# A change to a kernel

A Trainium2 kernel in Tile. Each change is traced through the code before it is run; then its result is given, and at the end why.

## The inputs

From the reference program:

~~~python
D_MODEL = 1024
BATCH = 1
SEQ = 2048
DEPTH = 1
CHUNK = 64
D_SSM = D_MODEL // 2
SSM_GROUP = 16
N_SSM_GROUPS = D_SSM // SSM_GROUP
SSM_STATE = 64
D_RWKV = D_MODEL // 2
RWKV_HEAD = 64
N_RWKV_HEADS = D_RWKV // RWKV_HEAD
DECAY_LORA = 64
AAA_LORA = 64
GATE_LORA = 128
D_RWKV_IN = 3 * D_RWKV + GATE_LORA + DECAY_LORA + AAA_LORA
D_IN = D_SSM + D_RWKV_IN + 2 * D_MODEL
D_FF = 4 * D_MODEL
RMS_EPS = 1e-6
GN_EPS = 64e-5
L2_EPS = 1e-12
MIN_NEG_REAL = -1e-4
kernel_name = "hybrid_s5_rwkv7_gated_block"
_first_inputs = setup_inputs
_narrow_inputs = setup_inputs
~~~

The reference program's inputs, by name, type and shape:

~~~text
x: float32 [1, 2048, 1024]
norm1_g: float32 [1, 1024]
w_in: float32 [1, 1024, 4352]
lam_re: float32 [1, 32, 64]
lam_im: float32 [1, 32, 64]
log_dt: float32 [1, 32]
b_re: float32 [1, 32, 64, 16]
b_im: float32 [1, 32, 64, 16]
c_re: float32 [1, 32, 16, 64]
c_im: float32 [1, 32, 16, 64]
d_skip: float32 [1, 512]
w_glu: float32 [1, 512, 512]
b_glu: float32 [1, 512]
mu_rwkv: float32 [1, 1792]
w0: float32 [1, 512]
w2: float32 [1, 64, 512]
a0: float32 [1, 512]
a2: float32 [1, 64, 512]
g2: float32 [1, 128, 512]
k_k: float32 [1, 512]
k_a: float32 [1, 512]
r_k: float32 [1, 8, 64]
lnx_g: float32 [1, 512]
lnx_b: float32 [1, 512]
w_branch: float32 [1, 1024, 1024]
w_out: float32 [1, 1024, 1024]
norm2_g: float32 [1, 1024]
w_ff1: float32 [1, 1024, 4096]
w_ff2: float32 [1, 4096, 1024]
norm_f_g: float32 [1024]
~~~

## The kernel

This version passes the check below. Parts that the changes do not touch are left out, as marked.

~~~python
import math
from contextlib import ExitStack
import numpy as np
import concourse.bass as bass
import concourse.tile as tile
from concourse import mybir
from concourse._compat import with_exitstack
F32 = mybir.dt.float32
F32R = mybir.dt.float32r
U32 = mybir.dt.uint32
I32 = mybir.dt.int32
ACTF = mybir.ActivationFunctionType
ALU = mybir.AluOpType
PSUM = bass.MemoryType.PSUM
DRAM = bass.MemoryType.DRAM
S = 2048
DM = 1024
NK = DM // 128
WT = 512
NW = S // WT
KAPPA = math.exp(-0.5)
VEC = ["norm1_g", "mu_rwkv", "norm2_g", "b_glu", "w0", "a0", "k_k", "k_a", "r_k", "lnx_g", "lnx_b"]
VEC_N = {"norm1_g": 8, "mu_rwkv": 14, "norm2_g": 8}
VOFF = {}
# ... lines 25 to 28 left out
NVEC = _o
CST = [("ident", 128), ("r7", 16), ("bo", 128), ("bo64", 128), ("cent", 128), ("msi", 128),
       ("lvl", 320), ("i64", 64), ("rst", 512)]
COFF = {}
# ... lines 33 to 36 left out
NCST = _o
NCST_A = 144
def shape_constants():
    c = np.zeros((128, NCST), np.float32)
    def put(n, a):
        o, w = COFF[n]
        c[:, o:o + w] = a
# ... lines 44 to 58 left out
    put("rst", np.tile((np.arange(128) % 64 != 0).astype(np.float32), 4)[None, :])
    return np.concatenate([c, lv[0].astype(np.float32)], 1)
NCST_T = NCST + 64
def weave(main, *others, ratio=1):
    others = [g for g in others if g is not None]
    for _ in main:
        for _ in range(ratio):
            for g in list(others):
                if next(g, StopIteration) is StopIteration:
                    others.remove(g)
    for g in others:
        for _ in g:
            pass
def robin(*gens):
    gens = [g for g in gens if g is not None]
    live = [g for g in gens if not getattr(g, "side", False)]
    while live:
        for g in list(gens):
            if next(g, StopIteration) is StopIteration:
                gens.remove(g)
                if g in live:
                    live.remove(g)
class Side:
    side = True
    def __init__(self, g):
        self.g = g
    def __next__(self):
        return next(self.g)
    def __iter__(self):
        return self
class Late:
    def __init__(self, n=1):
        self.q, self.n = [], n
    def put(self, f):
        self.q.append(f)
        while len(self.q) > self.n:
            self.q.pop(0)()
    def flush(self):
        while self.q:
            self.q.pop(0)()
def mm3(nc, ps, wh, wl, xh, xl, start, stop):
    nc.tensor.matmul(ps, wh, xl, start=start, stop=False)
    nc.tensor.matmul(ps, wl, xh, start=False, stop=False)
    nc.tensor.matmul(ps, wh, xh, start=False, stop=stop)
class Net:
    pass
def split_const(x, n):
    parts = []
    for i in range(n):
        if i < n - 1:
            m, e = math.frexp(x)
            p = math.ldexp(round(m * 512), e - 9)
        else:
            p = x
        parts.append(p)
        x -= p
    return parts
def rms_scale(nc, pool, K, xt, name, sq):
    ss = pool.tile([128, 1], F32, tag="ss", name=f"ss{name}")
    nc.scalar.activation(sq, xt, ACTF.Square, accum_out=ss)
    rs = pool.tile([128, 1], F32, tag="rs", name=f"rs{name}")
    nc.gpsimd.tensor_scalar(rs, ss, 1.0 / DM, 1e-6, op0=ALU.mult, op1=ALU.add)
    rq = pool.tile([128, 1], F32, tag="rq", name=f"rq{name}")
    nc.gpsimd.tensor_tensor(rq, rs, K.mhalf, op=ALU.pow)
    return rq
def s5_stream(tc, nc, K, io, u_d, z_d, pool, ps):
    NP = 2
    st = pool.tile([128, 32], F32, name="lam")
    nc.sync.dma_start(st, io["lam"])
    ldt = pool.tile([128, 16], F32, name="ldt")
    for e in range(2):
        nc.sync.dma_start(ldt[64 * e:64 * e + 64, :], io["ldt"][e:e + 1, :].partition_broadcast(64))
    bc = pool.tile([128, 4, 16, 16], F32, name="bc")
    nc.sync.dma_start(bc, io["bc"])
    dsk = pool.tile([128, 512], F32, name="dsk")
    nc.sync.dma_start(dsk, io["dsk"].partition_broadcast(128))
    yield
    def t16(n):
        return pool.tile([128, 16], F32, name=n)
    V = nc.vector
# ... lines 139 to 141 left out
    MAGIC = 12582912.0
    en, er, ep, ex = t16("en"), t16("er"), t16("ep"), t16("ex")
    ei = [pool.tile([128, 16], I32, name=f"ei{i}") for i in range(2)]
# ... lines 145 to 148 left out
        V.tensor_scalar(en, en, MAGIC, None, op0=ALU.add)
        V.tensor_scalar(en, en, MAGIC, None, op0=ALU.subtract)
# ... lines 151 to 156 left out
        V.tensor_scalar(ep, ep, 1.0, None, op0=ALU.add)
        V.tensor_scalar(ex, en, -126.0, 127.0, op0=ALU.max, op1=ALU.min)
        V.tensor_tensor(en, en, ex, op=ALU.subtract)
# ... lines 160 to 167 left out
    V.tensor_tensor(al, lr, dt, op=ALU.mult)
    V.tensor_tensor(th, li, dt, op=ALU.mult)
# ... lines 170 to 172 left out
    V.tensor_scalar(kq, kq, MAGIC, None, op0=ALU.add)
    V.tensor_scalar(kq, kq, MAGIC, None, op0=ALU.subtract)
    cur = th
    for part in split_const(2.0 * math.pi, 4):
        V.scalar_tensor_tensor(r0, kq, -part, cur, op0=ALU.mult, op1=ALU.add)
        cur = r0
# ... lines 179 to 185 left out
    PW = pool.tile([128, 2, 9, 16], F32, name="PW")
    PR = pool.tile([128, 2, 9, 16], F32, name="PR")
    A8 = pool.tile([128, 2, 16, 16], F32, name="A8")
    NI = pool.tile([128, 2, 16, 16], F32, name="NI")
# ... lines 190 to 194 left out
    def cmul(orr, oi, ar, ai, br, bi):
        V.tensor_tensor(c1, ai, bi, op=ALU.mult)
        V.tensor_tensor(c2, ai, br, op=ALU.mult)
        V.tensor_tensor(orr, ar, br, op=ALU.mult)
        V.tensor_tensor(oi, ar, bi, op=ALU.mult)
        V.tensor_tensor(orr, orr, c1, op=ALU.subtract)
        V.tensor_tensor(oi, oi, c2, op=ALU.add)
# ... lines 202 to 213 left out
    V.tensor_tensor(den, lr, lr, op=ALU.mult)
    V.tensor_tensor(c1, li, li, op=ALU.mult)
    V.tensor_tensor(den, den, c1, op=ALU.add)
    V.reciprocal(den, den)
    V.tensor_scalar(xm1, PW[:, 0, 1, :], 1.0, None, op0=ALU.subtract)
    V.tensor_tensor(c1, xm1, lr, op=ALU.mult)
    V.tensor_tensor(c2, PW[:, 1, 1, :], li, op=ALU.mult)
    V.tensor_tensor(c1, c1, c2, op=ALU.add)
    V.tensor_tensor(qr, c1, den, op=ALU.mult)
    V.tensor_tensor(c1, PW[:, 1, 1, :], lr, op=ALU.mult)
    V.tensor_tensor(c2, xm1, li, op=ALU.mult)
    V.tensor_tensor(c1, c1, c2, op=ALU.subtract)
    V.tensor_tensor(qi, c1, den, op=ALU.mult)
    bb = pool.tile([128, 2, 16, 16], F32, name="bb")
    t256 = pool.tile([128, 16, 16], F32, tag="tg", name="t256")
# ... lines 229 to 236 left out
    CB = pool.tile([128, 2, NP, 2, 16], F32, name="CB")
    FB = pool.tile([128, 2, NP, 2, 8, 16], F32, name="FB")
    X = pool.tile([128, 2, NP, 257], F32, name="X")
    TZ = pool.tile([128, 8, 2 * NP, 16], F32, name="TZ")
# ... lines 241 to 245 left out
    def s5ps(n):
        return ps.tile([128, 512], F32, tag="s5", name=n)
    def prev_x(c0):
        return X[:, :, :, c0:c0 + 128]
    for q in range(16 // NP):
# ... lines 251 to 253 left out
        ut = pool.tile([128, 2, 8, fw], F32, tag="ut", name=f"ut{q}")
        for hf in range(2):
            nc.sync.dma_start(ut[:, hf], u_d.rearrange("(h c t) f -> h c t f", h=2, t=8)[hf, :, :, f0:f0 + fw])
        G = pool.tile([128, 2, NP, 8, 16], F32, tag="G", name=f"G{q}")
        tg = pool.tile([128, NP, 8, 16], F32, tag="tg", name=f"tg{q}")
        shp = [128, NP, 8, 16]
        def pw(a, i, lo):
            return a[:, i, lo:lo + 8, p0:p0 + NP].rearrange("p t g -> p g t").unsqueeze(3).to_broadcast(shp)
        def mb(a, i):
            return a[:, i, p0:p0 + NP, :].unsqueeze(2).to_broadcast(shp)
        V.tensor_tensor(G[:, 0], pw(PR, 0, 1), mb(bb, 0), op=ALU.mult)
        V.tensor_tensor(tg, pw(PR, 1, 1), mb(bb, 1), op=ALU.mult)
        V.tensor_tensor(G[:, 0], G[:, 0], tg, op=ALU.subtract)
        V.tensor_tensor(G[:, 1], pw(PR, 0, 1), mb(bb, 1), op=ALU.mult)
        V.tensor_tensor(tg, pw(PR, 1, 1), mb(bb, 0), op=ALU.mult)
# ... lines 269 to 273 left out
        F0 = pool.tile([128, 2, NP, 8, 16], F32, tag="F0", name=f"F0{q}")
        V.tensor_tensor(F0[:, 0], pw(PW, 0, 1), mb(bc, 2), op=ALU.mult)
        V.tensor_tensor(tg, pw(PW, 1, 1), mb(bc, 3), op=ALU.mult)
        V.tensor_tensor(F0[:, 0], F0[:, 0], tg, op=ALU.subtract)
        V.tensor_tensor(F0[:, 1], pw(PW, 1, 1), mb(bc, 2), op=ALU.mult)
        V.tensor_tensor(tg, pw(PW, 0, 1), mb(bc, 3), op=ALU.mult)
# ... lines 280 to 292 left out
        E = pool.tile([128, 2, NP, 128], F32, tag="E", name=f"E{q}")
# ... lines 294 to 299 left out
        KK = pool.tile([128, 2 * NP, 16], F32, tag="KK", name=f"KK{q}")
# ... lines 301 to 306 left out
        ug = pool.tile([128, 2, 2 * NP, 8, 16], F32, tag="ug", name=f"ug{q}")
# ... lines 308 to 310 left out
        uT = pool.tile([128, 2 * NP, 256], F32, tag="uT", name=f"uT{q}")
# ... lines 312 to 320 left out
        for g in range(NP):
            px = s5ps(f"px{q}_{g}")
            for ri in range(2):
                for e in range(2):
                    nc.tensor.matmul(px[64 * e:64 * e + 64, ri * 256:ri * 256 + 256],
                                     E[:, ri, g, 64 * e:64 * e + 64], uT[:, 2 * g + e, :], start=True, stop=True)
            nc.scalar.copy(X[:, :, g, 1:257], px.rearrange("p (r c) -> p r c", r=2))
        yield
        XB = X[:, :, :, 1:257].rearrange("p r g (b i) -> p r g b i", i=16)
        m1 = pool.tile([128, 2, NP, 16], F32, tag="m1", name=f"m1{q}")
        m2 = pool.tile([128, 2, NP, 16], F32, tag="m2", name=f"m2{q}")
        def cof(a, ri, k, n):
            return a[:, ri, k, p0:p0 + NP].unsqueeze(2).to_broadcast([128, NP, n])
        def caxpy(dst, src, k, n, d1, d2):
            for ri in range(2):
                V.tensor_tensor(d1[:, ri, :, 0:n], src[ri], cof(A8, 0, k, n), op=ALU.mult)
                V.tensor_tensor(d2[:, ri, :, 0:n], src[1 - ri], cof(NI, ri, k, n), op=ALU.mult)
            V.tensor_tensor(d1[:, :, :, 0:n], d1[:, :, :, 0:n], d2[:, :, :, 0:n], op=ALU.add)
            V.tensor_tensor(dst, dst, d1[:, :, :, 0:n], op=ALU.add)
# ... lines 340 to 347 left out
        f1 = pool.tile([128, 15, 15], F32, tag="f1", name=f"f1{q}")
        f2 = pool.tile([128, 15, 15], F32, tag="f2", name=f"f2{q}")
        for g in range(NP):
            for ri in range(2):
                def pwb(a, r):
                    return a[:, r, 0:15, p0 + g].unsqueeze(1).to_broadcast([128, 15, 15])
                def car(r):
                    return XB[:, r, g, 0:15, 15:16].to_broadcast([128, 15, 15])
# ... lines 356 to 361 left out
        zt = pool.tile([128, 2, 8, fw], F32, tag="ut", name=f"zt{q}")
        for hf in range(2):
            c0 = 128 * hf
            py = s5ps(f"py{q}_{hf}")
            for g in range(NP):
                o = g * 256
                for e in range(2):
# ... lines 369 to 371 left out
                    for ri in range(2):
                        nc.tensor.matmul(py[:, oe:oe + 128], X[:, ri, g, c0:c0 + 128],
                                         FB[:, ri, g, e].rearrange("p t m -> p (t m)"), start=False, stop=(ri == 1))
            nc.scalar.activation(zt[:, hf].rearrange("p t (g m) -> p g t m", m=16),
                                 py.rearrange("p (g t m) -> p g t m", t=8, m=16), ACTF.Gelu_apprx_tanh)
            nc.sync.dma_start(z_d.rearrange("(h c t) f -> h c t f", h=2, t=8)[hf, :, :, f0:f0 + fw], zt[:, hf])
            yield
def phase_a(tc, nc, K, io, u_d, pm_d, h_d, z_d):
    with ExitStack() as st:
        hpool = st.enter_context(tc.tile_pool(name="a_h", bufs=1))
        psm = st.enter_context(tc.tile_pool(name="a_psm", bufs=4, space=PSUM))
        pss = st.enter_context(tc.tile_pool(name="a_pss", bufs=4, space=PSUM))
        HH = [hpool.tile([128, NK, S // 2], F32R, name=f"hh{i}") for i in range(2)]
        HL = [hpool.tile([128, NK, S // 2], F32R, name=f"hl{i}") for i in range(2)]
        g1 = K.vec("norm1_g")
        with ExitStack() as s2:
            np_ = s2.enter_context(tc.tile_pool(name="a_n", bufs=2))
            wuh = np_.tile([128, 4, NK, 128], F32R, name="wuh", bufs=1)
            wul = np_.tile([128, 4, NK, 128], F32R, name="wul", bufs=1)
            def norm_window(w):
                xn = []
                for i in range(4):
                    t = 4 * w + i
                    xt = np_.tile([128, DM], F32, tag="xt", name=f"xt{t}")
                    nc.sync.dma_start(xt, io["x"][128 * t:128 * t + 128, :])
                    xs = np_.tile([128, DM], F32, tag="xn", name=f"xn{t}", bufs=5)
                    rq = rms_scale(nc, np_, K, xt, f"a{t}", xs)
                    nc.vector.tensor_scalar(xs, xt, rq, None, op0=ALU.mult)
                    xn.append(xs)
                    yield
                o = 512 * (w % 2)
                for k in range(NK):
                    pt = pss.tile([128, 512], F32, tag="s5", name=f"pt{w}_{k}")
                    for i in range(4):
                        nc.tensor.transpose(pt[:, 128 * i:128 * i + 128], xn[i][:, 128 * k:128 * k + 128], K.ident)
                    hh = HH[w // 2][:, k, o:o + 512]
                    hl = HL[w // 2][:, k, o:o + 512]
                    nc.scalar.activation(hh, pt, ACTF.Copy, scale=g1[:, k:k + 1])
                    nc.vector.scalar_tensor_tensor(hl, pt, g1[:, k:k + 1], hh, op0=ALU.mult, op1=ALU.subtract)
                    if k % 2:
                        yield
                spill.append(w)
            spill = []
            def do_spill():
                while spill:
                    w = spill.pop(0)
                    o = 512 * (w % 2)
                    nc.sync.dma_start(h_d[0, w], HH[w // 2][:, :, o:o + 512].bitcast(F32))
                    nc.sync.dma_start(h_d[1, w], HL[w // 2][:, :, o:o + 512].bitcast(F32))
            def u_half(h):
                late = Late()
                for t in range(8):
                    pu = psm.tile([128, 512], F32, tag="mm", name=f"u{h}_{t}")
# ... lines 425 to 433 left out
                    us = np_.tile([128, 512], F32, tag="us", name=f"us{h}_{t}")
                    nc.scalar.copy(us, pu)
                    late.put(lambda t=t, us=us: nc.sync.dma_start(
                        u_d.rearrange("(h c t) f -> h c t f", h=2, t=8)[h, :, t, :], us))
                    yield
                late.flush()
            def wu_load():
                for m in range(4):
                    wr = np_.tile([128, NK, 128], F32, tag="wur", name=f"wur{m}")
                    nc.sync.dma_start(wr, io["win"][m])
                    nc.vector.tensor_copy(wuh[:, m], wr)
                    nc.gpsimd.tensor_tensor(wul[:, m], wr, wuh[:, m], op=ALU.subtract)
                    yield
            weave(norm_window(0))
            weave(norm_window(1), wu_load())
            def rest():
                yield from norm_window(2)
                yield from norm_window(3)
# ... lines 452 to 454 left out
        wp = st.enter_context(tc.tile_pool(name="a_w", bufs=2))
        sp = st.enter_context(tc.tile_pool(name="a_s5", bufs=1))
        mu = K.vec("mu_rwkv")
        om = wp.tile([128, 14], F32, name="om", bufs=1)
        nc.vector.tensor_scalar(om, mu, -1.0, 1.0, op0=ALU.mult, op1=ALU.add)
        def load(m):
            wr = wp.tile([128, NK, 128], F32, tag="wr", name=f"wr{m}")
            nc.sync.dma_start(wr, io["win"][m])
            wh = wp.tile([128, NK, 128], F32R, tag="wh", name=f"wh{m}")
            wl = wp.tile([128, NK, 128], F32R, tag="wl", name=f"wl{m}")
            nc.scalar.copy(wh, wr)
            nc.gpsimd.tensor_tensor(wl, wr, wh, op=ALU.subtract)
            return wh, wl
        def dense():
            nxt = load(4)
            late = Late()
            for m in range(4, 18):
                wh, wl = nxt
                if m + 1 < 18:
                    nxt = load(m + 1)
                last = None
                i = m - 4
                for w in range(NW):
                    pp = psm.tile([128, 512], F32, tag="mm", name=f"p{m}_{w}")
                    o = 512 * (w % 2)
                    for k in range(NK):
                        mm3(nc, pp, wh[:, k], wl[:, k], HH[w // 2][:, k, o:o + 512], HL[w // 2][:, k, o:o + 512],
                            k == 0, k == NK - 1)
                        if k == 3:
                            yield
                    sg = wp.tile([128, 512], F32, tag="sg", name=f"sg{m}_{w}", bufs=3)
                    nc.scalar.activation(sg, pp, ACTF.Copy, scale=om[:, i:i + 1])
                    nc.vector.scalar_tensor_tensor(sg[:, 1:512], pp[:, 0:511], mu[:, i:i + 1], sg[:, 1:512],
                                                   op0=ALU.mult, op1=ALU.add)
                    if w:
                        nc.vector.scalar_tensor_tensor(sg[:, 0:1], last, mu[:, i:i + 1], sg[:, 0:1],
                                                       op0=ALU.mult, op1=ALU.add)
                    if w < NW - 1:
                        last = wp.tile([128, 1], F32, tag="lc", name=f"lc{m}_{w}")
                        nc.vector.tensor_copy(last, pp[:, 511:512])
                    late.put(lambda i=i, w=w, sg=sg: nc.sync.dma_start(
                        pm_d[128 * i:128 * i + 128, 512 * w:512 * w + 512], sg))
                    yield
            late.flush()
        weave(dense(), s5_stream(tc, nc, K, io, u_d, z_d, sp, pss))
def phase_b(tc, nc, K, io, pm_d, ob_d, h_d, gt_d):
    V, A, P, T = nc.vector, nc.scalar, nc.gpsimd, nc.tensor
    NS = S // 128
    with ExitStack() as st:
        cp = st.enter_context(tc.tile_pool(name="b_c", bufs=1))
        ep = st.enter_context(tc.tile_pool(name="b_e", bufs=1))
        xp = st.enter_context(tc.tile_pool(name="b_x", bufs=3))
        ip = st.enter_context(tc.tile_pool(name="b_i", bufs=1))
        gw = st.enter_context(tc.tile_pool(name="b_w", bufs=1))
        psd = st.enter_context(tc.tile_pool(name="b_pd", bufs=2, space=PSUM))
        psg = st.enter_context(tc.tile_pool(name="b_pg", bufs=2, space=PSUM))
        psi = st.enter_context(tc.tile_pool(name="b_pi", bufs=2, space=PSUM))
        psc = st.enter_context(tc.tile_pool(name="b_pc", bufs=1, space=PSUM))
        psy = st.enter_context(tc.tile_pool(name="b_py", bufs=1, space=PSUM))
        ct = cp.tile([128, NCST_T], F32, name="cstb")
        nc.sync.dma_start(ct, io["cst"])
        def cst(n):
            o, w = COFF[n]
            return ct[:, o:o + w]
# ... lines 519 to 525 left out
        lora = cp.tile([128, 512], F32, name="lora")
        nc.sync.dma_start(lora, io["lora"])
        g2 = cp.tile([128, 512], F32, name="g2")
# ... lines 529 to 531 left out
        ika = cp.tile([128, 4], F32, name="ika")
        V.tensor_scalar(ika, k_a, -1.0, 1.0, op0=ALU.mult, op1=ALU.add)
        geps = cp.tile([128, 1], F32, name="geps")
        P.memset(geps, 64e-5)
        cmid = cp.tile([128, 4, 2 * NS + 1], F32, name="cmid")
        eend = cp.tile([128, 4, 2 * NS + 1], F32, name="eend")
        gam = cp.tile([128, 4, 2 * NS + 1], F32, name="gam")
        P.memset(eend, 0.0)
        SB = [cp.tile([128, 4, 128], F32, name=f"SB{i}") for i in range(2)]
        for t in SB:
            P.memset(t, 0.0)
        def gps(n):
            return psg.tile([128, 512], F32, tag="g", name=n)
        D = [dict() for _ in range(NS)]
        def load(s):
            d = D[s]
            for i, n in enumerate(("rm", "km", "vm")):
                d[n] = xp.tile([128, 4, 128], F32, tag=n, name=f"{n}{s}", bufs=3 if n == "vm" else 2)
                nc.sync.dma_start(d[n], pm_d[512 * i:512 * i + 512, 128 * s:128 * s + 128].rearrange(
                    "(h p) t -> p h t", p=128))
            d["xl"] = ep.tile([128, 2, 128], F32, tag="xl", name=f"xl{s}", bufs=2)
            nc.sync.dma_start(d["xl"], pm_d[1536:1792, 128 * s:128 * s + 128].rearrange("(h p) t -> p h t", p=128))
        def fl(a):
            return a.rearrange("p h t -> p (h t)")
        def elem(s):
# ... lines 557 to 562 left out
            def tmp(n):
                return ep.tile([128, 4, 128], F32, tag=n, name=f"{n}{s}")
            A.activation(xl[0:64, 1, :], xl[0:64, 1, :], ACTF.Tanh)
            sg = xp.tile([128, 128], F32, tag="sgx", name=f"sgx{s}", bufs=3)
            A.activation(sg, xl[:, 0, :], ACTF.Sigmoid)
            d["sgx"] = sg
            kr = tmp("kr")
            V.tensor_tensor(kr, km, k_k.unsqueeze(2).to_broadcast([128, 4, 128]), op=ALU.mult)
# ... lines 571 to 575 left out
            sig, aa = tmp("sig"), xp.tile([128, 4, 128], F32, tag="aa", name=f"aa{s}", bufs=2)
# ... lines 577 to 594 left out
            for c in range(2):
                V.tensor_tensor(ev[:, :, c, :], ev[:, :, c, :],
                                cmid[:, :, 2 * s + c:2 * s + c + 1].to_broadcast([128, 4, 64]), op=ALU.subtract)
            P.tensor_copy(eend[:, :, 2 * s + 1:2 * s + 3], ev[:, :, :, 63])
            P.tensor_tensor(sig, e1, sig, op=ALU.subtract)
            ga = gam[:, :, 2 * s:2 * s + 2]
            P.tensor_tensor(ga, eend[:, :, 2 * s:2 * s + 2], cm, op=ALU.add)
# ... lines 602 to 605 left out
            for h in range(4):
                kf = ep.tile([128, 128], F32, tag=f"kf{h}", name=f"kf{s}_{h}")
# ... lines 608 to 612 left out
            AR = xp.tile([128, 4, 2, 128], F32, tag="AR", name=f"AR{s}")
# ... lines 614 to 635 left out
            kt = xp.tile([128, 4, 128], F32, tag="kt", name=f"kt{s}", bufs=2)
            V.tensor_tensor(fl(kt), fl(km), fl(e3), op=ALU.mult)
            d["kt"] = kt
            bv = xp.tile([128, 4, 128], F32, tag="bv", name=f"bv{s}", bufs=3)
# ... lines 640 to 642 left out
        def inv(s):
            d = D[s]
            AR, bt, kt, vm = d["AR"], d["bt"], d["kt"], d["vm"]
            VU = ip.tile([128, 2, 512], F32, tag="VU", name=f"VU{s}", bufs=2)
            KB = ip.tile([128, 2, 512], F32, tag="KB", name=f"KB{s}", bufs=2)
            TM = [ip.tile([128, 4, 2, 2, 64], F32, tag=f"TM{c}", name=f"TM{c}_{s}", bufs=2) for c in range(2)]
# ... lines 649 to 662 left out
            Y = ip.tile([128, 8, 64], F32, tag="Y", name=f"Y{s}", bufs=2)
            X = ip.tile([128, 8, 64], F32, tag="X", name=f"X{s}", bufs=1)
# ... lines 665 to 671 left out
            for c in range(2):
                oc = slice(64 - 64 * c, 128 - 64 * c)
                A.copy(VU[oc, c, :], vp[oc, :])
            for c in range(2):
                tc_ = slice(64 * c, 64 * c + 64)
# ... lines 677 to 680 left out
            for c in range(2):
# ... lines 682 to 684 left out
                for h in range(4):
                    T.matmul(kp[oc, 128 * h:128 * h + 128], kt[:, h, tc_], K.ident, start=True, stop=True)
                    T.matmul(kp[tc_, 128 * h:128 * h + 128], bt[:, h, tc_], K.ident, start=True, stop=True)
                A.copy(KB[:, c, :], kp)
            for _ in levels(s, (2,)):
                yield
# ... lines 691 to 697 left out
            MV = ip.tile([128, 512], F32, tag="MV", name=f"MV{s}", bufs=2)
            A.copy(MV, mv)
            d["MV"] = MV
            for _ in levels(s, (4, 8, 16, 32)):
                yield
        def levels(s, bs):
            d = D[s]
            TM, X, Y = d["TM"], d["X"], d["Y"]
            for b in bs:
                pp = psi.tile([128, 512], F32, tag="i", name=f"P{s}_{b}")
                for c in range(2):
                    tc_ = slice(64 * c, 64 * c + 64)
                    for h in range(8):
                        T.matmul(pp[tc_, 64 * h:64 * h + 64], TM[c][tc_, h // 2, h % 2, 0, :], X[tc_, h, :],
                                 start=True, stop=True)
                Ps = ip.tile([128, 8, 64], F32, tag="Ps", name=f"Ps{s}_{b}", bufs=2)
                A.copy(Ps.rearrange("p h t -> p (h t)"), pp)
                yield
                dp = psi.tile([128, 512], F32, tag="i", name=f"D{s}_{b}")
# ... lines 717 to 725 left out
        def chain(s):
            d = D[s]
            AR, VU, KB, TM, Y, MV = d["AR"], d["VU"], d["KB"], d["TM"], d["Y"], d["MV"]
            yp = psy.tile([128, 512], F32, tag="y", name=f"y{s}")
            for c in range(2):
# ... lines 731 to 733 left out
                rp = psc.tile([128, 512], F32, tag="c", name=f"R{n}")
                for h in range(4):
                    T.matmul(rp[tc_, 128 * h:128 * h + 128], AR[:, h, 0, tc_], S0[:, h, :], start=True, stop=True)
                R = ip.tile([128, 512], F32, tag="R", name=f"Rs{n}", bufs=2)
                V.tensor_tensor(R[tc_, :], rp[tc_, :], MV[tc_, :], op=ALU.add)
                yield
                up = psc.tile([128, 512], F32, tag="c", name=f"U{n}")
                for h in range(8):
                    T.matmul(up[tc_, 64 * h:64 * h + 64], Y[tc_, h, :], R[tc_, 64 * h:64 * h + 64],
                             start=True, stop=True)
                A.copy(VU[tc_, c, :], up[tc_, :])
                yield
                if n < 2 * NS - 1:
                    sp = psc.tile([128, 512], F32, tag="c", name=f"S{n}")
# ... lines 748 to 767 left out
            ys = ip.tile([128, 512], F32, tag="ys", name=f"ys{s}", bufs=2)
            A.copy(ys, yp)
            y2 = ip.tile([128, 512], F32, tag="y2", name=f"y2{s}")
            A.activation(y2, yp, ACTF.Square)
# ... lines 772 to 780 left out
            yield
            gp = gps(f"gt{s}")
            for h in range(4):
                T.matmul(gp[:, 128 * h:128 * h + 128], g2[:, 128 * h:128 * h + 128], d["sgx"], start=True, stop=True)
            bv = d["bv"]
            for h in range(4):
# ... lines 787 to 789 left out
            yield
            V.tensor_tensor(ys, ys, gp, op=ALU.mult)
            nc.sync.dma_start(ob_d[:, 128 * s:128 * s + 128].rearrange("(h p) t -> p h t", p=128),
                              ys.rearrange("p (h t) -> p h t", h=4))
            D[s] = None
        def gates():
            late = Late()
            def loadw(m):
                wr = gw.tile([128, NK, 128], F32, tag="wr", name=f"gwr{m}")
                nc.sync.dma_start(wr, io["win"][18 + m % 16])
                wh = gw.tile([128, NK, 128], F32R, tag="wh", name=f"gwh{m}", bufs=2)
                wl = gw.tile([128, NK, 128], F32R, tag="wl", name=f"gwl{m}", bufs=2)
                A.copy(wh, wr)
                P.tensor_tensor(wl, wr, wh, op=ALU.subtract)
                return wh, wl
            nxt = None
            for w in range(NW):
                hs = []
                for k in range(NK):
                    r = []
                    for i in range(2):
                        t = gw.tile([128, 512], F32R, tag=f"h{i}{k}", name=f"gh{w}_{i}{k}")
                        nc.sync.dma_start(t.bitcast(F32), h_d[i, w, :, k, :])
                        r.append(t)
                    hs.append(r)
                if nxt is None:
                    nxt = loadw(0)
                for _ in range(5):
                    yield
                for m in range(16):
                    wh, wl = nxt
                    j = 16 * w + m
                    if j + 1 < 16 * NW:
                        nxt = loadw(j + 1)
                    pp = psd.tile([128, 512], F32, tag="d", name=f"gp{j}")
                    for k in range(NK):
                        mm3(nc, pp, wh[:, k], wl[:, k], hs[k][0], hs[k][1], k == 0, k == NK - 1)
                        if k % 2 and k < NK - 1:
                            yield
                    sg = gw.tile([128, 512], F32, tag="sg", name=f"gs{j}", bufs=2)
                    A.copy(sg, pp)
                    late.put(lambda m=m, w=w, sg=sg: nc.sync.dma_start(
                        gt_d[128 * m:128 * m + 128, 512 * w:512 * w + 512], sg))
                    yield
            late.flush()
        gg = Side(gates())
        for i in range(NS + 2):
# ... lines 837 to 839 left out
        for _ in gg:
            pass
def phase_c(tc, nc, K, io, z_d, oa_d, ob_d, gt_d, x1_d):
    V, A, P, T = nc.vector, nc.scalar, nc.gpsimd, nc.tensor
    with ExitStack() as st:
        psm = st.enter_context(tc.tile_pool(name="c_m", bufs=4, space=PSUM))
        pso = st.enter_context(tc.tile_pool(name="c_o", bufs=4, space=PSUM))
        wp = st.enter_context(tc.tile_pool(name="c_w", bufs=1))
        wbh = wp.tile([128, 8, NK, 128], F32R, name="wbh")
        wbl = wp.tile([128, 8, NK, 128], F32R, name="wbl")
        def load_wbr():
            for f in range(8):
                wr = wp.tile([128, NK, 128], F32, tag="wr", name=f"wbr{f}", bufs=2)
                nc.sync.dma_start(wr, io["wbr"][f])
                A.copy(wbh[:, f], wr)
                P.tensor_tensor(wbl[:, f], wr, wbh[:, f], op=ALU.subtract)
                yield
        with ExitStack() as s2:
            gp = s2.enter_context(tc.tile_pool(name="c_g", bufs=2))
            wr = gp.tile([128, 4, 512], F32, name="wgr", bufs=1)
            nc.sync.dma_start(wr, io["wglu"])
            wgh = gp.tile([128, 4, 512], F32R, name="wgh", bufs=1)
            wgl = gp.tile([128, 4, 512], F32R, name="wgl", bufs=1)
            A.copy(wgh, wr)
            V.tensor_tensor(wgl, wr, wgh, op=ALU.subtract)
            bg = K.vec("b_glu")
            def loadz(w):
                zs = []
                for i in range(4):
                    zt = gp.tile([128, 512], F32, tag="zt", name=f"zt{w}_{i}", bufs=8)
                    nc.sync.dma_start(zt, z_d[512 * w + 128 * i:512 * w + 128 * i + 128, :])
                    zs.append(zt)
                return zs
            def tr(w, zs):
                z32 = gp.tile([128, 4, 512], F32, tag="z32", name=f"z32{w}")
                zh = gp.tile([128, 4, 512], F32R, tag="zh", name=f"zh{w}")
                zl = gp.tile([128, 4, 512], F32R, tag="zl", name=f"zl{w}")
                for k in range(4):
                    pt = pso.tile([128, 512], F32, tag="o", name=f"zt{w}_{k}")
                    for i in range(4):
                        T.transpose(pt[:, 128 * i:128 * i + 128], zs[i][:, 128 * k:128 * k + 128], K.ident)
                    A.copy(zh[:, k], pt)
                    V.tensor_copy(z32[:, k], pt)
                    P.tensor_tensor(zl[:, k], z32[:, k], zh[:, k], op=ALU.subtract)
                return z32, zh, zl
            def glu():
                zs = loadz(0)
                cur = tr(0, zs)
                nz = loadz(1)
                for w in range(NW):
                    z32, zh, zl = cur
                    if w + 1 < NW:
                        cur = tr(w + 1, nz)
                        if w + 2 < NW:
                            nz = loadz(w + 2)
                    for m in range(4):
                        pp = psm.tile([128, 512], F32, tag="m", name=f"g{w}_{m}")
                        for k in range(4):
                            ws = slice(128 * m, 128 * m + 128)
                            mm3(nc, pp, wgh[:, k, ws], wgl[:, k, ws], zh[:, k], zl[:, k], k == 0, k == 3)
                        sg = gp.tile([128, 512], F32, tag="sg", name=f"sg{w}_{m}")
                        A.activation(sg, pp, ACTF.Sigmoid, bias=bg[:, m:m + 1])
                        V.tensor_tensor(sg, sg, z32[:, m], op=ALU.mult)
                        nc.sync.dma_start(oa_d[128 * m:128 * m + 128, 512 * w:512 * w + 512], sg)
                        yield
            weave(glu(), load_wbr())
        xp = st.enter_context(tc.tile_pool(name="c_x", bufs=2))
        def loado(w):
            r = []
            ts = slice(512 * w, 512 * w + 512)
            for i, src in enumerate((oa_d, ob_d)):
                t = xp.tile([128, 4, 512], F32, tag="or", name=f"or{w}_{i}")
                nc.sync.dma_start(t, src[:, ts].rearrange("(k p) t -> p k t", p=128))
                r.append(t)
            return r
        def splito(w, r):
            oh = xp.tile([128, 8, 512], F32R, tag="oh", name=f"oh{w}", bufs=1)
            ol = xp.tile([128, 8, 512], F32R, tag="ol", name=f"ol{w}", bufs=1)
            for i in range(2):
                for k in range(4):
                    A.copy(oh[:, 4 * i + k], r[i][:, k])
                    V.tensor_tensor(ol[:, 4 * i + k], r[i][:, k], oh[:, 4 * i + k], op=ALU.subtract)
            return oh, ol
        def loadg(f, w):
            ts = slice(512 * w, 512 * w + 512)
            r = []
            for i in range(2):
                t = xp.tile([128, 512], F32, tag=f"g{i}", name=f"g{i}_{w}_{f}", bufs=2)
                nc.sync.dma_start(t, gt_d[1024 * i + 128 * f:1024 * i + 128 * f + 128, ts])
                r.append(t)
            return r
        def loadw(n, k):
            wr = xp.tile([128, 512], F32, tag="wor", name=f"wor{n}_{k}", bufs=2)
            nc.sync.dma_start(wr, io["wout"][n % 2, k])
            wh = xp.tile([128, 512], F32R, tag="woh", name=f"woh{n}_{k}", bufs=3)
            wl = xp.tile([128, 512], F32R, tag="wol", name=f"wol{n}_{k}", bufs=3)
            A.copy(wh, wr)
            P.tensor_tensor(wl, wr, wh, op=ALU.subtract)
            return wh, wl
        raw = loado(0)
        gts = loadg(0, 0)
        for w in range(NW):
            oh, ol = splito(w, raw)
            if w + 1 < NW:
                raw = loado(w + 1)
            mh = [xp.tile([128, 512], F32R, tag=f"mh{f}", name=f"mh{w}_{f}", bufs=1) for f in range(8)]
            ml = [xp.tile([128, 512], F32R, tag=f"ml{f}", name=f"ml{w}_{f}", bufs=1) for f in range(8)]
            for f in range(8):
                g = gts
                if f < 7 or w + 1 < NW:
                    gts = loadg((f + 1) % 8, w + (f + 1) // 8)
                t = []
                for i in range(2):
                    pp = psm.tile([128, 512], F32, tag="m", name=f"b{w}_{f}_{i}")
                    for k in range(4):
                        kk = 4 * i + k
                        mm3(nc, pp, wbh[:, f, kk], wbl[:, f, kk], oh[:, kk], ol[:, kk], k == 0, k == 3)
                    A.activation(g[i], g[i], ACTF.Sigmoid)
                    V.tensor_tensor(g[i], g[i], pp, op=ALU.mult)
                P.tensor_tensor(g[0], g[0], g[1], op=ALU.add)
                A.copy(mh[f], g[0])
                V.tensor_tensor(ml[f], g[0], mh[f], op=ALU.subtract)
                if f == 6:
                    nw = loadw(0, 0)
                if f == 7:
                    nw2 = loadw(0, 1)
            for n in range(2):
                po = [pso.tile([128, 512], F32, tag="o", name=f"o{w}_{n}_{i}") for i in range(4)]
                for k in range(8):
                    wh, wl = nw
                    nw = nw2
                    j = 8 * n + k + 2
                    if j < 16:
                        nw2 = loadw(j // 8, j % 8)
                    for i in range(4):
                        mm3(nc, po[i], mh[k][:, 128 * i:128 * i + 128], ml[k][:, 128 * i:128 * i + 128], wh, wl,
                            k == 0, k == 7)
                for i in range(4):
                    t0 = 512 * w + 128 * i
                    xt = xp.tile([128, 512], F32, tag="xt", name=f"xt{w}_{n}_{i}", bufs=2)
                    nc.sync.dma_start(xt, io["x"][t0:t0 + 128, 512 * n:512 * n + 512])
                    V.tensor_tensor(xt, xt, po[i], op=ALU.add)
                    nc.sync.dma_start(x1_d[t0:t0 + 128, 512 * n:512 * n + 512], xt)
def phase_d(tc, nc, K, io, x1_d, out):
    V, A, P, T = nc.vector, nc.scalar, nc.gpsimd, nc.tensor
    HS = S // 2
    NT = HS // 128
    FB = 2
    NF = 32
    with ExitStack() as st:
        ps1 = st.enter_context(tc.tile_pool(name="d_1", bufs=4, space=PSUM))
        ps2 = st.enter_context(tc.tile_pool(name="d_2", bufs=4, space=PSUM))
        hp = st.enter_context(tc.tile_pool(name="d_h", bufs=1))
        wp = st.enter_context(tc.tile_pool(name="d_w", bufs=2))
        xp = st.enter_context(tc.tile_pool(name="d_x", bufs=2))
        g2 = K.vec("norm2_g")
        nfg = hp.tile([128, DM], F32, name="nfg")
        nc.sync.dma_start(nfg, io["nfg"].partition_broadcast(128))
        def load1(m):
            wr = wp.tile([128, NK, 128], F32, tag="w1r", name=f"w1r{m}", bufs=1)
            nc.sync.dma_start(wr, io["w1"][m % NF])
            wh = wp.tile([128, NK, 128], F32R, tag="w1h", name=f"w1h{m}")
            wl = wp.tile([128, NK, 128], F32R, tag="w1l", name=f"w1l{m}")
            A.copy(wh, wr)
            P.tensor_tensor(wl, wr, wh, op=ALU.subtract)
            return wh, wl
        def load2(m):
            wr = wp.tile([128, DM], F32, tag="w2r", name=f"w2r{m}", bufs=1)
            nc.sync.dma_start(wr, io["w2"][m % NF])
            wh = wp.tile([128, DM], F32R, tag="w2h", name=f"w2h{m}", bufs=3)
            wl = wp.tile([128, DM], F32R, tag="w2l", name=f"w2l{m}", bufs=3)
            A.copy(wh, wr)
            V.tensor_tensor(wl, wr, wh, op=ALU.subtract)
            return wh, wl
        n1 = load1(0)
        for half in range(2):
            acc = []
            hh = [hp.tile([128, NK, 512], F32R, tag=f"hh{i}", name=f"hh{half}_{i}") for i in range(2)]
            hl = [hp.tile([128, NK, 512], F32R, tag=f"hl{i}", name=f"hl{half}_{i}") for i in range(2)]
            for wi in range(2):
                xn = []
                for i in range(4):
                    t = 4 * wi + i
                    ac = hp.tile([128, DM], F32, tag=f"acc{t}", name=f"acc{half}_{t}")
                    r0 = half * HS + 128 * t
                    nc.sync.dma_start(ac, x1_d[r0:r0 + 128, :])
                    xs = xp.tile([128, DM], F32, tag="xn", name=f"dxn{half}_{t}", bufs=4)
                    rq = rms_scale(nc, xp, K, ac, f"d{half}_{t}", xs)
                    V.tensor_scalar(xs, ac, rq, None, op0=ALU.mult)
                    acc.append(ac)
                    xn.append(xs)
                for k in range(NK):
                    pt = ps2.tile([128, 512], F32, tag="2", name=f"dpt{half}_{wi}_{k}")
                    for i in range(4):
                        T.transpose(pt[:, 128 * i:128 * i + 128], xn[i][:, 128 * k:128 * k + 128], K.ident)
                    A.activation(hh[wi][:, k], pt, ACTF.Copy, scale=g2[:, k:k + 1])
                    V.scalar_tensor_tensor(hl[wi][:, k], pt, g2[:, k:k + 1], hh[wi][:, k], op0=ALU.mult,
                                           op1=ALU.subtract)
            def ff1(m):
                nonlocal n1
                wh, wl = n1
                gm = half * NF + m
                if gm + 1 < 2 * NF:
                    n1 = load1(gm + 1)
                mh = hp.tile([128, HS], F32R, tag=f"mh{m % (2 * FB)}", name=f"mh{gm}")
                ml = hp.tile([128, HS], F32R, tag=f"ml{m % (2 * FB)}", name=f"ml{gm}")
                for wi in range(2):
                    pp = ps1.tile([128, 512], F32, tag="1", name=f"f{gm}_{wi}")
                    for k in range(NK):
                        mm3(nc, pp, wh[:, k], wl[:, k], hh[wi][:, k], hl[wi][:, k], k == 0, k == NK - 1)
                    r = xp.tile([128, 512], F32, tag="r", name=f"r{gm}_{wi}")
                    A.activation(r, pp, ACTF.Relu)
                    ws = slice(512 * wi, 512 * wi + 512)
                    P.tensor_tensor(r, r, r, op=ALU.mult)
                    A.copy(mh[:, ws], r)
                    V.tensor_tensor(ml[:, ws], r, mh[:, ws], op=ALU.subtract)
                return mh, ml
            def ff2(mids, ws2, last):
                for t in range(NT):
                    tsl = slice(128 * t, 128 * t + 128)
                    for n in range(2):
                        ns = slice(512 * n, 512 * n + 512)
                        pp = ps2.tile([128, 512], F32, tag="2", name=f"s{half}_{t}_{n}")
                        for j in range(FB):
                            mm3(nc, pp, mids[j][0][:, tsl], mids[j][1][:, tsl], ws2[j][0][:, ns], ws2[j][1][:, ns],
                                j == 0, j == FB - 1)
                        V.tensor_tensor(acc[t][:, ns], acc[t][:, ns], pp, op=ALU.add)
                    if last:
                        jk = xp.tile([128, DM], F32, tag="xn", name=f"jk{half}_{t}", bufs=4)
                        rq = rms_scale(nc, xp, K, acc[t], f"e{half}_{t}", jk)
                        V.scalar_tensor_tensor(acc[t], acc[t], rq, nfg, op0=ALU.mult, op1=ALU.mult)
                        r0 = half * HS + 128 * t
                        nc.sync.dma_start(out[r0:r0 + 128, :], acc[t])
            NB = NF // FB
# ... lines 1074 to 1080 left out
def setup(tc, nc, st, io):
    K = Net()
    cp = st.enter_context(tc.tile_pool(name="glob", bufs=1))
    ca = cp.tile([128, NCST_A], F32, name="csta")
    nc.sync.dma_start(ca, io["cst"][:, 0:NCST_A])
    vec = cp.tile([128, NVEC], F32, name="vec")
# ... lines 1087 to 1089 left out
    K.mhalf = cp.tile([128, 1], F32, name="mhalf")
    nc.gpsimd.memset(K.mhalf, -0.5)
    K.vec = lambda n: vec[:, VOFF[n]:VOFF[n] + VEC_N.get(n, 4)]
    return K
def lay_out(inputs):
# ... lines 1095 to 1097 left out
    def cols(a):
        return a.reshape(-1, 128).T
    o["x"] = c(f["x"].reshape(S, DM))
    o["vec"] = c(np.concatenate([cols(f[n].reshape(-1)) for n in VEC], 1))
    o["win"] = c(f["w_in"][0].reshape(8, 128, 34, 128).transpose(2, 1, 0, 3))
    o["wglu"] = c(f["w_glu"][0].reshape(4, 128, 512).transpose(1, 0, 2))
    o["wbr"] = c(f["w_branch"][0].reshape(8, 128, 8, 128).transpose(2, 1, 0, 3))
    o["wout"] = c(f["w_out"][0].reshape(8, 128, 2, 512).transpose(2, 0, 1, 3))
# ... lines 1106 to 1110 left out
    def ep(a):
        return a.reshape(16, 128, 16).transpose(1, 0, 2)
# ... lines 1113 to 1120 left out
def tile_hybrid_block(ctx: ExitStack, tc: tile.TileContext, io: dict, out: bass.AP):
    nc = tc.nc
    dp = ctx.enter_context(tc.tile_pool(name="dram", bufs=1, space=DRAM))
    u_d = dp.tile([S, 512], F32, name="u_d")
    pm_d = dp.tile([1792, S], F32, name="pm_d")
    gt_d = dp.tile([2 * DM, S], F32, name="gt_d")
    h_d = dp.tile([2, NW, 128, NK, WT], F32, name="h_d")
    z_d = dp.tile([S, 512], F32, name="z_d")
    ob_d = dp.tile([512, S], F32, name="ob_d")
    oa_d = dp.tile([512, S], F32, name="oa_d")
    x1_d = dp.tile([S, DM], F32, name="x1_d")
    with tc.manual_schedule():
        K = setup(tc, nc, ctx, io)
        phase_a(tc, nc, K, io, u_d, pm_d, h_d, z_d)
        phase_b(tc, nc, K, io, pm_d, ob_d, h_d, gt_d)
        phase_c(tc, nc, K, io, z_d, oa_d, ob_d, gt_d, x1_d)
        phase_d(tc, nc, K, io, x1_d, out)
_OUTS = [((S, DM), 'float32')]
def kernel(**inputs):
# ... lines 1140 to 1143 left out
    arrays, io = {}, {}
    for name, a in laid.items():
        arrays[f"in_{name}_dram"] = a
        io[name] = nc.dram_tensor(f"in_{name}_dram", a.shape, mybir.dt.from_np(a.dtype), kind="ExternalInput").ap()
    out = nc.dram_tensor("out_0_dram", _OUTS[0][0], F32, kind="ExternalOutput").ap()
# ... lines 1149 to 1153 left out
~~~

## The check

Each version is built for the chip and then run in the instruction-level simulator with its race detector on. The run must end, and the outputs must be finite and agree with the reference within bounds. A version can fail by a data race, a semaphore race, a deadlock, NaN or inf, wrong values, a read of memory that it has not written, or a refusal by the build. The simulator fills memory that was never written with NaN and refuses most reads of bytes that still belong to an earlier tile. Tile gives a tile its slot at its first write; tiles of one tag take their slots in the order in which the code first writes them, while other ready work may be reordered; a deadlock over slots is found when the kernel is built. The race detector takes semaphore waits and drains, with what follows from them, as order. Queue order serves between TensorE's matmuls and transposes, except in the row-tile case below; on another engine it does not order a compute instruction's write after an earlier compute instruction's read, whatever the distance. It also counts as data races, when nothing orders them, two engines on one PSUM bank and 32-partition quadrant, reads included; two matmuls from different row tiles of one tiling mode into one bank and quadrant; and two Pool instructions in which different Q7 cores both read or both write the same 16 partitions, the cores being counted from each operand's start partition. A wait on an engine's compute instruction covers its earlier compute instructions. Most reads of SBUF or PSUM bytes last written under another tensor's name are refused, padding included.

## Change 1, to the kernel above

~~~diff
--- before.py
+++ after.py
@@ -842,11 +842,12 @@
 def phase_c(tc, nc, K, io, z_d, oa_d, ob_d, gt_d, x1_d):
     V, A, P, T = nc.vector, nc.scalar, nc.gpsimd, nc.tensor
     with ExitStack() as st:
-        psm = st.enter_context(tc.tile_pool(name="c_m", bufs=4, space=PSUM))
-        pso = st.enter_context(tc.tile_pool(name="c_o", bufs=4, space=PSUM))
+        psm = st.enter_context(tc.tile_pool(name="c_m", bufs=8, space=PSUM))
         wp = st.enter_context(tc.tile_pool(name="c_w", bufs=1))
         wbh = wp.tile([128, 8, NK, 128], F32R, name="wbh")
         wbl = wp.tile([128, 8, NK, 128], F32R, name="wbl")
+        def bank(n):
+            return psm.tile([128, 512], F32, tag="m", name=n)
         def load_wbr():
             for f in range(8):
                 wr = wp.tile([128, NK, 128], F32, tag="wr", name=f"wbr{f}", bufs=2)
@@ -857,11 +858,8 @@
         with ExitStack() as s2:
             gp = s2.enter_context(tc.tile_pool(name="c_g", bufs=2))
             wr = gp.tile([128, 4, 512], F32, name="wgr", bufs=1)
-            nc.sync.dma_start(wr, io["wglu"])
             wgh = gp.tile([128, 4, 512], F32R, name="wgh", bufs=1)
             wgl = gp.tile([128, 4, 512], F32R, name="wgl", bufs=1)
-            A.copy(wgh, wr)
-            V.tensor_tensor(wgl, wr, wgh, op=ALU.subtract)
             bg = K.vec("b_glu")
             def loadz(w):
                 zs = []
@@ -875,34 +873,43 @@
                 zh = gp.tile([128, 4, 512], F32R, tag="zh", name=f"zh{w}")
                 zl = gp.tile([128, 4, 512], F32R, tag="zl", name=f"zl{w}")
                 for k in range(4):
-                    pt = pso.tile([128, 512], F32, tag="o", name=f"zt{w}_{k}")
+                    pt = bank(f"zt{w}_{k}")
                     for i in range(4):
                         T.transpose(pt[:, 128 * i:128 * i + 128], zs[i][:, 128 * k:128 * k + 128], K.ident)
                     A.copy(zh[:, k], pt)
                     V.tensor_copy(z32[:, k], pt)
                     P.tensor_tensor(zl[:, k], z32[:, k], zh[:, k], op=ALU.subtract)
                 return z32, zh, zl
+            late = Late(2)
             def glu():
                 zs = loadz(0)
+                for k in range(4):
+                    nc.sync.dma_start(wr[:, k], io["wglu"][:, k])
+                nz = loadz(1)
                 cur = tr(0, zs)
-                nz = loadz(1)
+                for k in range(4):
+                    A.copy(wgh[:, k], wr[:, k])
+                    V.tensor_tensor(wgl[:, k], wr[:, k], wgh[:, k], op=ALU.subtract)
+                yield
                 for w in range(NW):
                     z32, zh, zl = cur
-                    if w + 1 < NW:
-                        cur = tr(w + 1, nz)
-                        if w + 2 < NW:
-                            nz = loadz(w + 2)
                     for m in range(4):
-                        pp = psm.tile([128, 512], F32, tag="m", name=f"g{w}_{m}")
+                        pp = bank(f"g{w}_{m}")
                         for k in range(4):
                             ws = slice(128 * m, 128 * m + 128)
                             mm3(nc, pp, wgh[:, k, ws], wgl[:, k, ws], zh[:, k], zl[:, k], k == 0, k == 3)
-                        sg = gp.tile([128, 512], F32, tag="sg", name=f"sg{w}_{m}")
+                        sg = gp.tile([128, 512], F32, tag="sg", name=f"sg{w}_{m}", bufs=4)
                         A.activation(sg, pp, ACTF.Sigmoid, bias=bg[:, m:m + 1])
                         V.tensor_tensor(sg, sg, z32[:, m], op=ALU.mult)
-                        nc.sync.dma_start(oa_d[128 * m:128 * m + 128, 512 * w:512 * w + 512], sg)
+                        late.put(lambda w=w, m=m, sg=sg: nc.sync.dma_start(
+                            oa_d[128 * m:128 * m + 128, 512 * w:512 * w + 512], sg))
+                        if m == 1 and w + 1 < NW:
+                            cur = tr(w + 1, nz)
+                            if w + 2 < NW:
+                                nz = loadz(w + 2)
                         yield
             weave(glu(), load_wbr())
+            late.flush()
         xp = st.enter_context(tc.tile_pool(name="c_x", bufs=2))
         def loado(w):
             r = []
@@ -936,21 +943,22 @@
             A.copy(wh, wr)
             P.tensor_tensor(wl, wr, wh, op=ALU.subtract)
             return wh, wl
-        raw = loado(0)
+        late = Late(4)
+        cur = splito(0, loado(0))
         gts = loadg(0, 0)
         for w in range(NW):
-            oh, ol = splito(w, raw)
+            oh, ol = cur
             if w + 1 < NW:
                 raw = loado(w + 1)
             mh = [xp.tile([128, 512], F32R, tag=f"mh{f}", name=f"mh{w}_{f}", bufs=1) for f in range(8)]
             ml = [xp.tile([128, 512], F32R, tag=f"ml{f}", name=f"ml{w}_{f}", bufs=1) for f in range(8)]
+            wq = []
             for f in range(8):
                 g = gts
                 if f < 7 or w + 1 < NW:
                     gts = loadg((f + 1) % 8, w + (f + 1) // 8)
-                t = []
                 for i in range(2):
-                    pp = psm.tile([128, 512], F32, tag="m", name=f"b{w}_{f}_{i}")
+                    pp = bank(f"b{w}_{f}_{i}")
                     for k in range(4):
                         kk = 4 * i + k
                         mm3(nc, pp, wbh[:, f, kk], wbl[:, f, kk], oh[:, kk], ol[:, kk], k == 0, k == 3)
@@ -959,27 +967,35 @@
                 P.tensor_tensor(g[0], g[0], g[1], op=ALU.add)
                 A.copy(mh[f], g[0])
                 V.tensor_tensor(ml[f], g[0], mh[f], op=ALU.subtract)
-                if f == 6:
-                    nw = loadw(0, 0)
-                if f == 7:
-                    nw2 = loadw(0, 1)
+                if f == 3:
+                    late.flush()
+                if f >= 6:
+                    wq.append(loadw(0, f - 6))
+            if w + 1 < NW:
+                cur = splito(w + 1, raw)
             for n in range(2):
-                po = [pso.tile([128, 512], F32, tag="o", name=f"o{w}_{n}_{i}") for i in range(4)]
+                po = [bank(f"o{w}_{n}_{i}") for i in range(4)]
+                xs = []
                 for k in range(8):
-                    wh, wl = nw
-                    nw = nw2
+                    wh, wl = wq.pop(0)
                     j = 8 * n + k + 2
                     if j < 16:
-                        nw2 = loadw(j // 8, j % 8)
+                        wq.append(loadw(j // 8, j % 8))
+                    if k >= 4:
+                        i = k - 4
+                        t0 = 512 * w + 128 * i
+                        xt = xp.tile([128, 512], F32, tag="xt", name=f"xt{w}_{n}_{i}", bufs=4)
+                        nc.sync.dma_start(xt, io["x"][t0:t0 + 128, 512 * n:512 * n + 512])
+                        xs.append(xt)
                     for i in range(4):
                         mm3(nc, po[i], mh[k][:, 128 * i:128 * i + 128], ml[k][:, 128 * i:128 * i + 128], wh, wl,
                             k == 0, k == 7)
                 for i in range(4):
                     t0 = 512 * w + 128 * i
-                    xt = xp.tile([128, 512], F32, tag="xt", name=f"xt{w}_{n}_{i}", bufs=2)
-                    nc.sync.dma_start(xt, io["x"][t0:t0 + 128, 512 * n:512 * n + 512])
-                    V.tensor_tensor(xt, xt, po[i], op=ALU.add)
-                    nc.sync.dma_start(x1_d[t0:t0 + 128, 512 * n:512 * n + 512], xt)
+                    V.tensor_tensor(xs[i], xs[i], po[i], op=ALU.add)
+                    late.put(lambda t0=t0, n=n, xt=xs[i]: nc.sync.dma_start(
+                        x1_d[t0:t0 + 128, 512 * n:512 * n + 512], xt))
+        late.flush()
 def phase_d(tc, nc, K, io, x1_d, out):
     V, A, P, T = nc.vector, nc.scalar, nc.gpsimd, nc.tensor
     HS = S // 2
~~~

### Trace

1. Hunks in order.
 - Pools: `psm` (4 banks) and `pso` (4 banks) become one `psm` with `bufs=8`, tag "m", reached through `bank(n)`.
 - Glu weights: the load of `wr` and the splits into `wgh`/`wgl` move into `glu()`, in slices by `k`.
 - `tr`: `pt` comes from `bank`.
 - `glu`: `loadz(1)` goes before `tr(0)`; `tr(w + 1)` moves to after `m == 1`; `sg` gets `bufs=4`; the `oa_d` store goes through `Late(2)`, flushed after the weave.
 - Main loop: `late = Late(4)`; `splito(w + 1, raw)` moves to after the `f` loop; flush at `f == 3`; weights go through the list `wq`.
 - Output: `xt` gets `bufs=4`, is loaded at `k >= 4`, added after the `k` loop, and stored through `late`; there is a final flush.

2. PSUM: `bank` tiles are [128, 512] fp32, 2048 bytes, so one bank each. Eight slots fill the 8 banks that the Trainium skill gives per partition, and the old total was also 4 + 4. Is a bank ever wanted while its reader is still to be written in the code? In glu, four `pt` tiles are copied out inside `tr`, and each `pp` is read by `A.activation` at once. In the main loop each `b` tile is read by `V.tensor_tensor(g[i], g[i], pp, op=ALU.mult)` in its own trip. The four `po` are live together for one `n`, and no other bank is taken until they are added. At most 4 are held at once. Closed by the add `V.tensor_tensor(xs[i], xs[i], po[i], op=ALU.add)`, which precedes the next `bank` call.

3. Same-bank engines: `A.copy(zh[:, k], pt)` and `V.tensor_copy(z32[:, k], pt)` read one bank from two engines, which the Trainium skill counts as a collision if unordered. The PSUM tile is one tensor, and Tile serializes two engines on one bank within a tensor. The hunk changes the tile's pool only, so that tracking applies to the new tile.

4. Weight slices: `nc.sync.dma_start(wr[:, k], io["wglu"][:, k])` is [128, 512] on both sides, four times, covering [128, 4, 512]. `A.copy(wgh[:, k], wr[:, k])` and the Vector subtract cover k = 0..3 before the first `yield`. The first `mm3` comes after it and reads `wgh[:, k, ws]`, whose bytes all have writers. `wr` in `glu` is the enclosing variable; `load_wbr` has its own local `wr`. No unwritten read.

5. `zt` with `bufs=8`: `loadz(0)` and `loadz(1)` take 8 slots. `loadz(2)` comes at w=0, m=1, after `tr(1, nz)`, and needs the slots of `zs(0)`, last read by `tr(0)`, written earlier. `loadz(3)` at w=1 needs those of `zs(1)`, read in `tr(1)`. At w=3 neither branch runs. `z32`/`zh`/`zl` have 2 slots: `tr(2)` at w=1, m=1 replaces set 0, last used at w=0, m=3. Closed.

6. `sg` with 4 slots against `Late(2)`: after the put of tile 2 the queue has length 3 and tile 0's store is issued. Tile 4 needs slot 0; by then the puts of 2 and 3 have issued the stores of 0 and 1. At most 2 are unissued, which is below 4. The last two go out at `late.flush()`, still inside `s2`, before `loado(0)` reads `oa_d`. Closed.

7. `splito`: `oh`/`ol` have one slot. `splito(1, raw)` stands after all 64 `mm3` of w=0, which are the last readers, and `oh, ol = cur` at w=1 picks it up. `raw` (tag "or", 2 slots): `loado(1)` follows `splito(0, ...)`, which was its predecessors' last reader. At w=3 no split is called. Closed by the guard `if w + 1 < NW`.

8. `wq`: f=6 and f=7 append weights 0 and 1. At n=0, k=0 one is popped and weight 2 appended. At j = 15 (n=1, k=5) the last is appended; k=6 and 7 pop the remaining two. `woh` has 3 slots: weight 3 replaces weight 0, whose matmuls were issued in the trip before. The list is empty at the end of n=1. Closed.

9. `xt`: is there always a released slot? At w=0, n=0, k=4..7 write four tiles by `nc.sync.dma_start(xt, io["x"][...])`, taking slots 0..3. After the `k` loop there are four adds and four `late.put`. `put` issues a store only `while len(self.q) > self.n`, with n = 4; lengths run 1, 2, 3, 4, so no store is issued. All four tiles still have an accessor to come.

10. At w=0, n=1, k=4 a fifth tile "xt0_1_0" is first written by a load on the sync queue. Its slot is that of "xt0_0_0", whose store must be finished first. That store is emitted by the fifth `put`, which stands after the add for n=1, i=0, itself after the k = 4..7 loads. Does a flush lie between? `late.flush()` runs at `f == 3`, which belongs to the next `w`, and at the end of all; neither is between n=0 and n=1. So the load waits for a store that comes later on the same sync queue, behind that load.

11. Could the store be moved ahead? The store of "xt0_0_0" depends only on the add of n=0, so a free scheduler could place it before the blocked load. The body runs under `with tc.manual_schedule():`, and the other `Late` users (`us`, `sg` in `dense`, in `gates` and in `glu`) keep fewer pending stores than slots, or issue the older store before its slot is needed, as a kept order requires. With the written order kept, the cycle is: load of the fifth tile, release of slot 0, store of the first tile, which is queued after that load. What `manual_schedule` does exactly is not printed, so some doubt remains.

12. A middle and a last trip: at w=1 the flush at `f == 3` empties the queue, and the same block recurs between n=0 and n=1; w=3 likewise. The first instance, at w=0, is decisive.

13. Space: in the main part `c_w` holds 32 + 32 + 8 KiB, and `c_x` holds or 16, oh/ol 32, g 8, wor 4, woh/wol 12, mh/ml 32, xt 8, together 184 KiB, before the small "glob" pool. The glu part is 72 + 96 = 168 KiB. Both are well under the roughly 208 KiB that the Trainium skill gives as usable. No refusal from space.

14. Weighing: banks, weight slices, `sg`, `wq` and `splito` close. The `xt` slots do not: four slots, four stores held by `Late(4)`, and a fifth load that precedes any of them. If order is kept, this is certain at w=0 and is found while slots are assigned at the build. The forecast is a deadlock over the `xt` slots; the only escape is a builder that lifts the stores ahead of the loads.

Verdict before the run: it deadlocks (chance of passing: 14 in 100).

### Result

The version deadlocked.

~~~text
DeadlockException: Deadlock detected!
Tile xt0_1_0_16772 (needed by I-16773, InstDMACopy from kernel.py::988) is waiting for a slot of tag 'xt' of pool 'c_x' (bufs=4); all of that tag's slots are held by xt0_0_0_16612, xt0_0_1_16632, xt0_0_2_16652, xt0_0_3_16672.
If the tiles on a line above must be live at the same time, raise bufs= for their tag or give some of them another tag.
  line 1165, in kernel: with tile.TileContext(nc) as tc:
~~~

## Trying a fix

Steps 9 and 10 found this fault: xt0_1_0 is the fifth tile, and the holders xt0_0_0 to xt0_0_3 are the four whose stores `Late(4)` keeps. Four kept plus four preloaded tiles need eight slots, which preserves both the early loads and the late stores.

~~~diff
--- before.py
+++ after.py
@@ -985,5 +985,5 @@
                         i = k - 4
                         t0 = 512 * w + 128 * i
-                        xt = xp.tile([128, 512], F32, tag="xt", name=f"xt{w}_{n}_{i}", bufs=4)
+                        xt = xp.tile([128, 512], F32, tag="xt", name=f"xt{w}_{n}_{i}", bufs=8)
                         nc.sync.dma_start(xt, io["x"][t0:t0 + 128, 512 * n:512 * n + 512])
                         xs.append(xt)
~~~

The n=1 loads take slots 4 to 7, and their four puts issue the stores of slots 0 to 3. The next trip's flush at `f == 3` issues the other four before those slots return. `c_x` grows by 8 KiB, making 192 KiB with `c_w`, before the small "glob" pool, under about 208 KiB. A second fault hidden behind the build's stop is the remaining risk; the other slot counts closed in the trace. Chance of passing: 91 in 100.

The patched version passed the check.

The run confirms that eight slots let the build finish and the check pass; the patched version was not run on a chip. The patch cures the fault for the check: `Late(4)` and the early loads stay, at a cost of 8 KiB per partition. By the code's order, `Late(0)` at the main loop's queue would also break the cycle, but give up the deferral; no run tried it. No run tested the change's other hunks alone.

## Why change 1 failed

The rule that decides the case is that a slot frees only when its tile's last access has finished, so where the written order is kept, as here under `tc.manual_schedule()`, and the access that frees it is on the same queue as the load that reuses it, that access must come before the load. It rests on the code's order and the message. Before the change, two slots sufficed because the load, the add and the store of each `xt` stood together in one trip, with nothing deferred.

On a chip. The build stops while the instructions are being ordered, so no program exists and nothing reaches a chip.

The trace in hindsight. The forecast was right. Steps 9 and 10 together decided it, and they hold. Step 11 left open what `manual_schedule` does, a matter not printed; the result settles that the stores were not lifted ahead of the blocked load. The recounts hold: 64 `mm3` in step 7, j = 15 at n=1, k=5 in step 8, 184 and 168 KiB in step 13. The patched version's pass agrees with step 14, which found the other slots, the banks and the weight slices closed.

To carry over. When stores are deferred through a queue such as `Late(n)`, compare the stores it can hold back, plus the tiles loaded before the next store is issued, with the slots of the stored tag, and check that a store or flush freeing a slot stands in the code before the next load that needs it.
